# A change to a kernel

A Trainium2 kernel in Tile. Each change is traced through the code before it is run; then its result is given, and at the end why.

## The inputs

From the reference program:

~~~python
D_MODEL = 2048
BATCH = 1
SEQ = 128
DEPTH = 2
DEC_BATCH = 1
DEC_SEQ = 256
PAST_LEN = 128
GRID_W = 64
HEAD_DIM = 128
ROPE_QUARTER = HEAD_DIM // 4
ROPE_THETA = 10000.0
NORM_EPS = 1e-6
Q_BLOCK = 128
A_HEADS = 8
A_DK = 128
A_DV = 128
A_CHUNK = 32
A_W = A_HEADS * A_DV
B_HEADS = 8
B_KV_HEADS = 2
B_GROUP = B_HEADS // B_KV_HEADS
B_W = B_HEADS * HEAD_DIM
C_HEADS = 16
C_KV_HEADS = 4
C_GROUP = C_HEADS // C_KV_HEADS
C_W = C_HEADS * HEAD_DIM
WINDOW = 128
L0_SIZES = (A_HEADS * A_DK, A_HEADS * A_DK, A_HEADS * A_DK, A_W, A_W,
            B_W, B_KV_HEADS * HEAD_DIM, B_KV_HEADS * HEAD_DIM, B_W)
L0_IN = 3 * A_HEADS * A_DK + 2 * A_W + 2 * B_W + 2 * B_KV_HEADS * HEAD_DIM
L1_SIZES = (C_W, C_KV_HEADS * HEAD_DIM, C_KV_HEADS * HEAD_DIM, C_W)
L1_IN = 2 * C_W + 2 * C_KV_HEADS * HEAD_DIM
kernel_name = "hybrid_hgrn2_axialgqa_swa_prefix_dit_step"
_drawn_inputs = setup_inputs
def setup_inputs(seed: int = 0) -> dict:
    key = jax.random.key(seed)
    ks = jax.random.split(key, 32)
    D = D_MODEL
    def nrm(k, shape, s):
        return jax.random.normal(k, shape, jnp.float32) * s
    return {
        "x_prompt": nrm(ks[0], (BATCH, SEQ, D), 1.0),
        "x_sample": nrm(ks[1], (DEC_BATCH, DEC_SEQ, D), 1.0),
        "state_l0_hgrn": nrm(ks[2], (DEC_BATCH, 2, A_HEADS, A_DK, A_DV), 0.5),
        "cache_l0_k": nrm(ks[3], (DEC_BATCH, PAST_LEN, B_KV_HEADS, HEAD_DIM), 1.0),
        "cache_l0_v": nrm(ks[4], (DEC_BATCH, PAST_LEN, B_KV_HEADS, HEAD_DIM), 1.0),
        "cache_l1_k": nrm(ks[5], (DEC_BATCH, PAST_LEN, C_KV_HEADS, HEAD_DIM), 1.0),
        "cache_l1_v": nrm(ks[6], (DEC_BATCH, PAST_LEN, C_KV_HEADS, HEAD_DIM), 1.0),
        "c": nrm(ks[7], (DEC_BATCH, D), 1.0),
        "c_ctx": nrm(ks[8], (D,), 1.0),
        "lb_gamma": nrm(ks[9], (DEPTH + 1, 2, A_HEADS * A_DK), 0.1),
        "l0_norm": 1.0 + nrm(ks[10], (D,), 0.1),
        "l0_w_mod": nrm(ks[11], (D, 3 * D), D ** -0.5),
        "l0_b_mod": nrm(ks[12], (3 * D,), 0.02),
        "l0_w_in": nrm(ks[13], (D, L0_IN), D ** -0.5),
        "l0_w_out": nrm(ks[14], (A_W + B_W, D), (A_W + B_W) ** -0.5),
        "l0_a_onorm": 1.0 + nrm(ks[15], (A_DV,), 0.1),
        "l0_b_qnorm": 1.0 + nrm(ks[16], (HEAD_DIM,), 0.1),
        "l0_b_knorm": 1.0 + nrm(ks[17], (HEAD_DIM,), 0.1),
        "l1_norm": 1.0 + nrm(ks[18], (D,), 0.1),
        "l1_w_mod": nrm(ks[19], (D, 3 * D), D ** -0.5),
        "l1_b_mod": nrm(ks[20], (3 * D,), 0.02),
        "l1_w_in": nrm(ks[21], (D, L1_IN), D ** -0.5),
        "l1_w_out": nrm(ks[22], (C_W, D), C_W ** -0.5),
        "l1_c_qnorm": 1.0 + nrm(ks[23], (HEAD_DIM,), 0.1),
        "l1_c_knorm": 1.0 + nrm(ks[24], (HEAD_DIM,), 0.1),
        "l1_c_sink": nrm(ks[25], (C_HEADS,), 0.5),
    }
def setup_inputs(seed=0):
    import zlib
    import numpy as np
    out = dict(_drawn_inputs(seed))
    spreads = {}
    factors = {'state_l0_hgrn': 22.838,
     'cache_l0_k': 3.755,
     'cache_l0_v': 3.163,
     'l0_b_qnorm': 8.0,
     'l1_c_qnorm': 8.0,
     'l1_c_sink': 8.0}
    for name, (base, spread) in spreads.items():
        noise = np.random.default_rng([zlib.crc32(name.encode()), seed]).standard_normal(out[name].shape)
        drawn = base * np.exp(spread * noise) if base else spread * noise
        out[name] = jnp.asarray(drawn.astype(out[name].dtype))
    for name, factor in factors.items():
        out[name] = (out[name] * factor).astype(out[name].dtype)
    return out
~~~

## The kernel

This version passes the check below.

~~~python
from contextlib import ExitStack
import concourse.bass as bass
import concourse.tile as tile
from concourse import mybir
from concourse._compat import with_exitstack
F32 = mybir.dt.float32
F32R = mybir.dt.float32r
U8 = mybir.dt.uint8
AF = mybir.ActivationFunctionType
ALU = mybir.AluOpType
AX = mybir.AxisListType
P = 128
D = 2048
KT = D // P
T = 384
EPS = 1e-6
NEG = -1e30
BOOST = 100000
LATER = 0
RATE = 1.7
RATE1 = 0.7
RATE2 = 0.4
ON_PE = (0, 4, 1, 5)
START = ((0, 1), (1, 2), (2, 4), (4, 8), (8, 12), (12, 16))
C_ID, C_ONE, C_SCAN, C_SEL, C_ALL = 0, 128, 256, 640, 646
C_COS, C_SIN, C_ALL2 = 0, 256, 512
@with_exitstack
def trunk_kernel(ctx: ExitStack, tc: tile.TileContext, I, O):
    nc = tc.nc
    PSUM = bass.MemoryType.PSUM
    cpool = ctx.enter_context(tc.tile_pool(name="cpool", bufs=1))
    wpool = ctx.enter_context(tc.tile_pool(name="wpool", bufs=1))
    hpool = ctx.enter_context(tc.tile_pool(name="hpool", bufs=1))
    tpool = ctx.enter_context(tc.tile_pool(name="tpool", bufs=1))
    mpool = ctx.enter_context(tc.tile_pool(name="mpool", bufs=1))
    psm = ctx.enter_context(tc.tile_pool(name="psm", bufs=4, space=PSUM))
    psx = ctx.enter_context(tc.tile_pool(name="psx", bufs=4, space=PSUM))
    uid = [0]
    def nm(s):
        uid[0] += 1
        return f"{s}_{uid[0]}"
    def px():
        return psx.tile([P, 512], F32, tag="px", name=nm("px"))
    def t6(tag, dt=F32):
        return tpool.tile([P, 1536], dt, tag=f"t{tag}", name=nm(f"t{tag}"))
    def small(n, tag="sm", bufs=3):
        return mpool.tile([P, n], F32, tag=f"{tag}{n}", name=nm(tag), bufs=bufs)
    queue, due = [], []
    def later(n, f):
        while len(due) <= n:
            due.append([])
        due[n].append(f)
    def step():
        if due:
            for f in due.pop(0):
                f()
        while queue:
            try:
                next(queue[0])
                return
            except StopIteration:
                queue.pop(0)
    def drain():
        while queue or due:
            step()
    ct = cpool.tile([P, C_ALL], F32, name="ct")
    nc.sync.dma_start(ct, I["consts"])
    mk = cpool.tile([P, 4 * P], U8, name="mk")
    mkf = t6("K")[:, 0:4 * P]
    nc.scalar.dma_start(mkf, I["masks"])
    nc.vector.tensor_copy(mk, mkf)
    ident = ct[:, C_ID:C_ID + P]
    ones = ct[:, C_ONE:C_ONE + P]
    one1 = ct[:, C_ONE:C_ONE + 1]
    scanm = ct[:, C_SCAN:C_SCAN + T]
    sel, sel4 = ct[:, C_SEL:C_SEL + 2], ct[:, C_SEL + 2:C_SEL + 6]
    m_ge, m_le, m_gt, m_lt = (mk[:, i * P:(i + 1) * P] for i in range(4))
    nhalf = cpool.tile([P, 48], F32, name="nhalf")
    nc.vector.memset(nhalf, -0.5)
    def load_x(tag, g, eng):
        t = t6(tag).rearrange("p (b c) -> p b c", b=3)
        cs = slice(g * 512, (g + 1) * 512)
        eng.dma_start(t[:, 0, :], I["x_prompt"][0, :, cs])
        eng.dma_start(t[:, 1:3, :], I["x_sample"][0, :, cs].rearrange("(b p) c -> p b c", p=P))
        return t
    xs = [load_x("ABCD"[g], g, nc.sync) for g in range(4)]
    rowa = mpool.tile([P, P], F32, tag="p512", bufs=2, name="rowa")
    rowb = mpool.tile([P, P], F32, tag="p512", bufs=2, name="rowb")
    nc.scalar.dma_start(rowb[0:16, :], I["c_ctx"].rearrange("(k p) -> k p", p=P))
    nc.scalar.dma_start(rowb[16:32, :], I["c"][0].rearrange("(k p) -> k p", p=P))
    nc.scalar.dma_start(rowb[32:80, :], I["lb_gamma"].rearrange("i d (h p) -> (i d h) p", p=P))
    for l in range(2):
        nc.scalar.dma_start(rowa[64 * l:64 * l + 16, :], I[f"l{l}_norm"].rearrange("(k p) -> k p", p=P))
        nc.scalar.dma_start(rowa[64 * l + 16:64 * l + 64, :], I[f"l{l}_b_mod"].rearrange("(k p) -> k p", p=P))
    pt = px()
    nc.tensor.transpose(pt[:, 0:80], rowb[0:80, :], ident[0:80, 0:80])
    nc.tensor.transpose(pt[:, 128:256], rowa, ident)
    par = cpool.tile([P, 256], F32, name="par")
    nc.vector.tensor_copy(par[:, 0:80], pt[:, 0:80])
    nc.vector.tensor_copy(par[:, 128:256], pt[:, 128:256])
    gcol = [par[:, 128 + 64 * l:128 + 64 * l + 16] for l in range(2)]
    bcol = [par[:, 128 + 64 * l + 16:128 + 64 * l + 64] for l in range(2)]
    cs32 = cpool.tile([P, KT * 32], F32, name="cs32").rearrange("p (k c) -> p k c", k=KT)
    nc.vector.memset(cs32, 0.0)
    th = small(32)
    nc.scalar.activation(th, par[:, 0:32], AF.Tanh, scale=0.5)
    nc.vector.scalar_tensor_tensor(out=th, in0=th, scalar=1.0, in1=par[:, 0:32], op0=ALU.add, op1=ALU.mult)
    csil = cpool.tile([P, KT, 2], F32, name="csil")
    thv = th.rearrange("p (c k) -> p k c", c=2)
    nc.vector.tensor_scalar(out=csil, in0=thv, scalar1=0.5, scalar2=None, op0=ALU.mult)
    nc.vector.tensor_copy(cs32[:, :, 0:2], csil)
    lbg = par[:, 32:80].rearrange("p (i c) -> p i c", i=3)
    lbm = small(16)
    nc.vector.tensor_tensor(out=lbm, in0=lbg[:, 0], in1=lbg[:, 1], op=ALU.max)
    nc.vector.tensor_tensor(out=lbm, in0=lbm, in1=lbg[:, 2], op=ALU.max)
    lbe = mpool.tile([P, 3, 16], F32, tag="lbe", name="lbe")
    nc.vector.tensor_tensor(out=lbe, in0=lbg, in1=lbm.unsqueeze(1).broadcast_to([P, 3, 16]), op=ALU.subtract)
    nc.scalar.activation(lbe, lbe, AF.Exp)
    lbs = small(16)
    nc.vector.tensor_tensor(out=lbs, in0=lbe[:, 0], in1=lbe[:, 1], op=ALU.add)
    nc.vector.tensor_tensor(out=lbs, in0=lbs, in1=lbe[:, 2], op=ALU.add)
    lb = cpool.tile([P, 16], F32, name="lb")
    nc.vector.reciprocal(lbs, lbs)
    nc.vector.tensor_tensor(out=lb, in0=lbe[:, 0], in1=lbs, op=ALU.mult)
    onh = cpool.tile([P, P], F32, name="onh")
    nc.scalar.dma_start(onh, I["l0_a_onorm"].partition_broadcast(P))
    nc.vector.tensor_scalar(out=onh, in0=onh, scalar1=0.5, scalar2=None, op0=ALU.mult)
    nsink = cpool.tile([P, 16], F32, name="nsink")
    nc.scalar.dma_start(nsink, I["l1_c_sink"].partition_broadcast(P))
    sink = cpool.tile([P, 16], F32, name="sink")
    nc.vector.tensor_copy(sink, nsink)
    nc.vector.tensor_scalar(out=nsink, in0=nsink, scalar1=-1.0, scalar2=None, op0=ALU.mult)
    def swap(out, a, b):
        for i in range(2):
            nc.vector.tensor_tensor(out=out[..., i, :], in0=a[..., 1 - i, :], in1=b[..., i, :], op=ALU.mult)
    def quart(ap):
        return ap.rearrange("p (a two q) -> p a two q", two=2, q=32)
    def rope_tables(w, cosb, sinb):
        wb = apool.tile([P, P], F32, tag=f"wb_{w[-5:]}", name=nm("wb"))
        nc.gpsimd.dma_start(wb, I[w].partition_broadcast(P))
        cw = apool.tile([P, 2, P], F32, tag=f"cw_{w[-5:]}", name=nm("cw"))
        sw = apool.tile([P, 2, P], F32, tag=f"sw_{w[-5:]}", name=nm("sw"))
        for b in range(2):
            nc.vector.tensor_tensor(out=cw[:, b], in0=cosb[:, b], in1=wb, op=ALU.mult)
            swap(quart(sw[:, b]), quart(wb), quart(sinb[:, b]))
        return wb, cw, sw
    modc = [cpool.tile([P, 48, 2], F32, name=f"modc{l}") for l in range(2)]
    acol = [cpool.tile([P, KT, 2], F32, name=f"acol{l}") for l in range(2)]
    def w_view(w, k0, nk, c0, n=512):
        return w[k0 * P:(k0 + nk) * P, c0:c0 + n].rearrange("(k p) c -> p k c", p=P)
    def mod_cols(l, k0, nk, cp):
        like = (lambda a: a.rearrange("p (h b) c -> p h b c", h=2)) if len(cp.shape) == 4 else (lambda a: a)
        nc.vector.tensor_tensor(
            out=like(modc[l][:, k0:k0 + nk, :]), in0=cp,
            in1=like(bcol[l][:, k0:k0 + nk].unsqueeze(2).broadcast_to([P, nk, 2])), op=ALU.add)
        if KT <= k0 < 2 * KT:
            q = slice(k0 - KT, k0 - KT + nk)
            nc.vector.scalar_tensor_tensor(
                out=acol[l][:, q, :], in0=modc[l][:, k0:k0 + nk, :], scalar=1.0,
                in1=gcol[l][:, q].unsqueeze(2).broadcast_to([P, nk, 2]), op0=ALU.add, op1=ALU.mult)
    def mod_pe(l, k0, nk, tag, bufs, lag=False):
        n = nk * P
        k8 = 8 // nk
        ps = px()
        raws = []
        def products(i):
            for j in range(k8):
                kt = k8 * i + j
                nc.tensor.matmul(ps[32 * (j % 4):32 * (j % 4) + 32, 0:n], lhsT=cs32[:, kt, :], rhs=raws[i][:, j],
                                 start=(kt < 4), stop=(kt >= KT - 4))
        for i in range(2 * nk):
            raw = wpool.tile([P, k8, n], F32, tag=tag, bufs=bufs, name=nm("mraw"))
            nc.sync.dma_start(raw, w_view(I[f"l{l}_w_mod"], k8 * i, k8, k0 * P, n))
            raws.append(raw)
            if not lag:
                products(i)
            elif i:
                products(i - 1)
            if i < 2 * nk - 1:
                yield
        if lag:
            yield 0
            products(2 * nk - 1)
        ev = mpool.tile([P, 512], F32, tag="t2", bufs=3, name=nm("ev"))
        nc.scalar.copy(ev[:, 0:n], ps[:, 0:n])
        if lag:
            yield 0
        cp = px()
        for b in range(nk):
            nc.tensor.matmul(cp[:, 2 * b:2 * b + 2], lhsT=ev[:, b * P:b * P + P], rhs=sel, start=True, stop=True)
        mod_cols(l, k0, nk, cp[:, 0:2 * nk].rearrange("p (k c) -> p k c", c=2))
        yield
    def mod_acc(l, grp):
        w = I[f"l{l}_w_mod"]
        acc = mpool.tile([P, 2, 512], F32, tag="acc", name=nm("acc"))
        for k2 in range(8):
            raw = wpool.tile([P, 2, 512], F32, tag="mraw", bufs=2, name=nm("mraw"))
            nc.sync.dma_start(raw, w_view(w, 2 * k2, 2, grp * 512))
            for j in range(2):
                for c in range(2):
                    s = csil[:, 2 * k2 + j, c:c + 1]
                    if k2 == 0 and j == 0:
                        nc.vector.tensor_scalar(out=acc[:, c], in0=raw[:, j], scalar1=s, scalar2=None, op0=ALU.mult)
                    else:
                        nc.vector.scalar_tensor_tensor(out=acc[:, c], in0=raw[:, j], scalar=s, in1=acc[:, c],
                                                       op0=ALU.mult, op1=ALU.add)
            yield 0 if k2 == 7 else None
        return acc
    def mod_dve(l, grp):
        acc = yield from mod_acc(l, grp)
        ps = px()
        for j in range(4):
            nc.tensor.matmul(ps[32 * j:32 * j + 32, 0:256], lhsT=ones[:, 0:32],
                             rhs=acc[:, j % 2, 256 * (j // 2):256 * (j // 2) + 256], start=True, stop=True)
        ev = mpool.tile([P, 512], F32, tag="t2", bufs=3, name=nm("ev"))
        nc.scalar.copy(ev[:, 0:256], ps[:, 0:256])
        yield 0
        cp = px()
        for b in range(2):
            nc.tensor.matmul(cp[:, 4 * b:4 * b + 4], lhsT=ev[:, b * P:b * P + P], rhs=sel4, start=True, stop=True)
        mod_cols(l, 4 * grp, 4, cp[:, 0:8].rearrange("p (b h c) -> p h b c", b=2, h=2))
        yield
    gates = {}
    def mod_gate(l, g, tag):
        acc = yield from mod_acc(l, 8 + g)
        bb = mpool.tile([P, 512], F32, tag="t2", bufs=3, name=nm("bb"))
        c0 = 2 * D + 512 * g
        nc.gpsimd.dma_start(bb, I[f"l{l}_b_mod"][c0:c0 + 512].partition_broadcast(P))
        gb = t6(tag)[:, 0:1024].rearrange("p (c n) -> p c n", c=2)
        for c in range(2):
            ps = px()
            nc.tensor.matmul(ps, lhsT=ones, rhs=acc[:, c], start=True, stop=True)
            nc.vector.tensor_tensor(out=gb[:, c], in0=ps, in1=bb, op=ALU.add)
        gates[l, g] = gb
        yield
    def mod_any(l, grp):
        if grp in ON_PE:
            yield from mod_pe(l, 4 * grp, 2, "mraw", 2, True)
            yield from mod_pe(l, 4 * grp + 2, 2, "mraw", 2, True)
        else:
            yield from mod_dve(l, grp)
    background = []
    pump_state = [0.0, 0.0]
    def unit():
        while background:
            try:
                next(background[0])
                return
            except StopIteration:
                background.pop(0)
    def pump():
        pump_state[0] += pump_state[1]
        while pump_state[0] >= 1.0:
            unit()
            pump_state[0] -= 1.0
    def finish(key):
        while key not in gates and background:
            unit()
    def w_pieces(w, c0, q):
        for k2 in range(2):
            kt = 4 * q + 2 * k2
            with tc.high_priority(BOOST):
                raw = wpool.tile([P, 2, 512], F32, tag="raw", bufs=5, name=nm("raw"))
                nc.sync.dma_start(raw, w_view(w, kt, 2, c0))
                hi = wpool.tile([P, 2, 512], F32R, tag="whi", bufs=2, name=nm("whi"))
                nc.scalar.copy(hi, raw)
                lo = wpool.tile([P, 2, 512], F32R, tag="wlo", bufs=2, name=nm("wlo"))
                nc.vector.tensor_tensor(out=lo, in0=raw, in1=hi.bitcast(F32), op=ALU.subtract)
            yield kt, hi, lo
    def group(w, c0, hq, fm, after=None):
        nt = 4 if fm else 3
        ps = [psm.tile([P, 512], F32, tag="mm", name=nm("mm")) for _ in range(nt)]
        for q in range(4):
            hh, hl = hq[q]
            for kt, hi, lo in w_pieces(w, c0, q):
                for c in range(nt):
                    cs = slice(c * P, c * P + P)
                    for k in range(2):
                        kq = kt + k - 4 * q
                        if fm:
                            ops = ((hi[:, k, cs], hh[:, kq]), (hi[:, k, cs], hl[:, kq]), (lo[:, k, cs], hh[:, kq]))
                        else:
                            ops = ((hh[:, kq, cs], hi[:, k]), (hh[:, kq, cs], lo[:, k]), (hl[:, kq, cs], hi[:, k]))
                        for i, (a, b) in enumerate(ops):
                            nc.tensor.matmul(ps[c][:, 0:T] if fm else ps[c], lhsT=a, rhs=b,
                                             start=(kt + k == 0 and i == 0), stop=(kt + k == KT - 1 and i == 2))
                step()
                pump()
            if after is not None:
                after(q)
        return ps
    def group_a(w, c0, hq, after=None):
        return group(w, c0, hq, True, after)
    def group_b(w, c0, hq, after=None):
        return group(w, c0, hq, False, after)
    def hq_tiles(q):
        return [hpool.tile([P, 4, T], F32R, tag=f"h{s}{q}", name=nm(f"h{s}{q}")) for s in ("h", "l")]
    def sum_sq(ss, x, g):
        for b in range(3):
            junk = mpool.tile([P, 512], F32, tag="t2", bufs=3, name=nm("junk"))
            nc.scalar.activation(junk, x[:, b, :], AF.Square, accum_out=ss[:, b, g:g + 1])
    def turn_x(x, xt, copy):
        for k in range(4):
            ps = px()
            for b in range(3):
                nc.tensor.transpose(ps[:, b * P:b * P + P], x[:, b, k * P:k * P + P], ident)
            copy(xt[:, k, :], ps[:, 0:T])
    def rpow(out, ss, n, eps):
        nc.vector.tensor_scalar(out=out, in0=ss, scalar1=1.0 / n, scalar2=eps, op0=ALU.mult, op1=ALU.add)
        nc.gpsimd.tensor_tensor(out=out, in0=out, in1=nhalf[:, 0:out.shape[1]], op=ALU.pow)
    def rstd_row(ss):
        r = small(3)
        nc.vector.tensor_reduce(out=r, in_=ss, axis=AX.X, op=ALU.add)
        rpow(r, r, D, EPS)
        dg = mpool.tile([P, 3, P], F32, tag="t2", bufs=3, name=nm("dg"))
        for b in range(3):
            nc.vector.tensor_scalar(out=dg[:, b], in0=ident, scalar1=r[:, b:b + 1], scalar2=None, op0=ALU.mult)
        ps = px()
        nc.tensor.matmul(ps[:, 0:T], lhsT=ones, rhs=dg.rearrange("p b t -> p (b t)"), start=True, stop=True)
        rb = mpool.tile([P, T], F32, tag="rb", name=nm("rb"))
        nc.scalar.copy(rb, ps[:, 0:T])
        return rb
    CT = ((0, slice(0, P)), (1, slice(P, T)))
    def modulate(l, q, xt, rb, hq=None, ks=range(4)):
        hh, hl = hq_tiles(q) if hq is None else hq
        for k in ks:
            kt = 4 * q + k
            t = mpool.tile([P, T], F32, tag="ht", bufs=2, name=nm("ht"))
            for c, s in CT:
                a, b = acol[l][:, kt, c:c + 1], modc[l][:, kt, c:c + 1]
                nc.vector.scalar_tensor_tensor(out=t[:, s], in0=xt[:, k, s], scalar=a, in1=rb[:, s],
                                               op0=ALU.mult, op1=ALU.mult)
                nc.scalar.activation(hh[:, k, s], t[:, s], AF.Identity, bias=b)
                nc.vector.scalar_tensor_tensor(out=hl[:, k, s], in0=t[:, s], scalar=b,
                                               in1=hh[:, k, s].bitcast(F32), op0=ALU.add, op1=ALU.subtract)
        return hh, hl
    def split(dst, k, src):
        nc.scalar.copy(dst[0][:, k], src)
        nc.vector.tensor_tensor(out=dst[1][:, k], in0=src, in1=dst[0][:, k].bitcast(F32), op=ALU.subtract)
    RS = 1.0 / P
    def k_prep(l, kv, kh, vv, tabs, pool, ck, cv):
        wb, cw, sw = tabs
        n = kh * P
        ss = small(3 * kh)
        for b in range(3):
            for h in range(kh):
                junk = mpool.tile([P, 512], F32, tag="t2", bufs=3, name=nm("junk"))
                nc.scalar.activation(junk[:, 0:P], kv[:, b, h * P:h * P + P], AF.Square,
                                     accum_out=ss[:, b * kh + h:b * kh + h + 1])
        rpow(ss, ss, P, EPS)
        kc = pool.tile([P, 768], F32, tag="p", bufs=2, name=nm("ck"))
        nc.gpsimd.dma_start(kc[:, 0:n], ck[0].rearrange("s h d -> s (h d)"))
        for b in range(3):
            k3 = kv[:, b, 0:n].rearrange("p (h d) -> p h d", d=P)
            rb = ss[:, b * kh:(b + 1) * kh].unsqueeze(2).broadcast_to([P, kh, P])
            if b == 0:
                nc.vector.tensor_tensor(out=k3, in0=k3, in1=rb, op=ALU.mult)
                nc.vector.tensor_tensor(out=k3, in0=k3, in1=wb.unsqueeze(1).broadcast_to([P, kh, P]), op=ALU.mult)
            else:
                rope(kv[:, b, 0:n], kh, cw[:, b - 1], sw[:, b - 1])
                nc.vector.tensor_tensor(out=k3, in0=k3, in1=rb, op=ALU.mult)
        nc.gpsimd.dma_start(O[f"k{l}"][0].rearrange("s h d -> s (h d)"), kv[:, 0, 0:n])
        nc.gpsimd.dma_start(O[f"v{l}"][0].rearrange("s h d -> s (h d)"), vv[:, 0, :])
        kT = pool.tile([P, 4, 512], F32, tag="kT", name=nm("kT"))
        for h in range(kh):
            ps = px()
            for i, src in enumerate((kv[:, 1, :], kv[:, 2, :], kc, kv[:, 0, :])):
                nc.tensor.transpose(ps[:, i * P:i * P + P], src[:, h * P:h * P + P], ident)
            nc.scalar.copy(kT[:, h], ps)
        vc = pool.tile([P, 512], F32, tag="cv", name=nm("cv"))
        nc.gpsimd.dma_start(vc[:, 0:n], cv[0].rearrange("s h d -> s (h d)"))
        vs = [vv[:, 1, :], vv[:, 2, :], vc, vv[:, 0, :]]
        return kT, vs
    def rope(x, nh, cw, sw):
        x3 = x.rearrange("p (h d) -> p h d", d=P)
        t2 = mpool.tile([P, 512], F32, tag="t2", bufs=3, name=nm("t2"))
        xv = x.rearrange("p (h a two q) -> p h a two q", h=nh, two=2, q=32)
        tv = t2[:, 0:nh * P].rearrange("p (h a two q) -> p h a two q", h=nh, two=2, q=32)
        sv = sw.rearrange("p (a two q) -> p a two q", two=2, q=32).unsqueeze(1).broadcast_to([P, nh, 2, 2, 32])
        for i in range(2):
            nc.vector.tensor_tensor(out=tv[:, :, :, i, :], in0=xv[:, :, :, 1 - i, :], in1=sv[:, :, :, i, :], op=ALU.mult)
        nc.vector.tensor_tensor(out=x3, in0=x3, in1=cw.unsqueeze(1).broadcast_to([P, nh, P]), op=ALU.mult)
        nc.vector.tensor_tensor(out=x, in0=x, in1=t2[:, 0:nh * P], op=ALU.add)
    def q_prep(qr, tabs, tag):
        wb, cw, sw = tabs
        rs = small(12, "rs", 4)
        for b in range(3):
            for h in range(4):
                junk = mpool.tile([P, 512], F32, tag="t2", bufs=3, name=nm("junk"))
                nc.scalar.activation(junk[:, 0:P], qr[:, b, h * P:h * P + P], AF.Square,
                                     accum_out=rs[:, 4 * b + h:4 * b + h + 1])
        rpow(rs, rs, 1.0, P * EPS)
        nrs = small(12, "nrs", 4)
        nc.vector.tensor_scalar(out=nrs, in0=rs, scalar1=-1.0, scalar2=None, op0=ALU.mult)
        q3 = qr[:, 0, :].rearrange("p (h d) -> p h d", d=P)
        nc.vector.tensor_tensor(out=q3, in0=q3, in1=wb.unsqueeze(1).broadcast_to([P, 4, P]), op=ALU.mult)
        for b in (1, 2):
            rope(qr[:, b, :], 4, cw[:, b - 1], sw[:, b - 1])
        qT = t6(tag).rearrange("p (b c) -> p b c", b=3)
        for b in range(3):
            ps = px()
            for h in range(4):
                nc.tensor.transpose(ps[:, h * P:h * P + P], qr[:, b, h * P:h * P + P], ident)
            nc.scalar.copy(qT[:, b], ps)
        return qT, rs, nrs
    def attend(l, g, units, qT, rs, nrs, kT, vs, oT, pool, pttags):
        def scores(b, hs, ptt):
            n = P if b == 0 else T
            nh = len(hs)
            i = 4 * b + hs[0]
            p = pool.tile([P, 768], F32, tag="p", bufs=2, name=nm("p"))[:, 0:nh * n].rearrange("p (h k) -> p h k", h=nh)
            mx, nb, sm = (small(nh, t, 4) for t in ("mx", "nb", "sum"))
            ss = []
            if b == 0:
                s = px()
                for j, h in enumerate(hs):
                    nc.tensor.matmul(s[:, j * P:j * P + P], lhsT=qT[:, b, h * P:h * P + P],
                                     rhs=kT[:, g, 3 * P:4 * P], start=True, stop=True)
                    ss.append(s[:, j * P:j * P + P])
                nc.vector.tensor_reduce(out=mx, in_=s.rearrange("p (h k) -> p h k", h=4), axis=AX.X, op=ALU.max)
            else:
                for j, h in enumerate(hs):
                    s = px()
                    nc.tensor.matmul(s[:, 0:n], lhsT=qT[:, b, h * P:h * P + P], rhs=kT[:, g, 0:n], start=True, stop=True)
                    if l == 1:
                        nc.vector.copy_predicated(s[:, P:2 * P] if b == 1 else s[:, 0:P], m_gt if b == 1 else m_lt, neg)
                    nc.vector.tensor_reduce(out=mx[:, j:j + 1], in_=s[:, 0:n], axis=AX.X, op=ALU.max)
                    ss.append(s[:, 0:n])
            nc.vector.tensor_tensor(out=nb, in0=mx, in1=nrs[:, i:i + nh], op=ALU.mult)
            if l == 1:
                sk = slice(4 * g + hs[0], 4 * g + hs[0] + nh)
                nc.vector.tensor_tensor(out=nb, in0=nb, in1=nsink[:, sk], op=ALU.min)
            for j in range(nh):
                nc.scalar.activation(p[:, j], ss[j], AF.Exp, bias=nb[:, j:j + 1], scale=rs[:, i + j:i + j + 1],
                                     accum_out=sm[:, j:j + 1])
            if l == 1:
                nc.vector.tensor_tensor(out=nb, in0=nb, in1=sink[:, sk], op=ALU.add)
                nc.scalar.activation(nb, nb, AF.Exp)
                nc.vector.tensor_tensor(out=sm, in0=sm, in1=nb, op=ALU.add)
            nc.vector.tensor_scalar(out=sm, in0=sm, scalar1=2.0, scalar2=None, op0=ALU.mult)
            nc.vector.reciprocal(sm, sm)
            for j in range(nh):
                nc.scalar.activation(p[:, j], p[:, j], AF.Copy, scale=sm[:, j:j + 1])
            later(0, lambda: turn(b, hs, p, ptt))
            if hs[-1] == 3:
                later(1, lambda: values(b, ptt))
        def turn(b, hs, p, ptt):
            if b == 0:
                pp = px()
                for j in range(4):
                    nc.tensor.transpose(pp[:, j * P:j * P + P], p[:, j], ident)
                nc.scalar.copy(ptt[:, 0], pp)
                return
            for j, h in enumerate(hs):
                pp = px()
                for k in range(3):
                    nc.tensor.transpose(pp[:, k * P:k * P + P], p[:, j, k * P:k * P + P], ident)
                nc.scalar.copy(ptt[:, :, h * P:h * P + P], pp[:, 0:T].rearrange("p (k c) -> p k c", c=P))
        def values(b, ptt):
            ks = (3,) if b == 0 else (0, 1, 2)
            o = px()
            for j, kb in enumerate(ks):
                nc.tensor.matmul(o, lhsT=vs[kb][:, g * P:g * P + P], rhs=ptt[:, j], start=(j == 0), stop=(j == len(ks) - 1))
            nc.scalar.copy(oT[:, :, b * P:b * P + P], o.rearrange("p (h t) -> p h t", h=4))
        for b in units:
            ptt = t6(pttags[b % 2]).rearrange("p (k c) -> p k c", k=3)
            for hs in ((0, 1, 2, 3),) if b == 0 else ((0, 1), (2, 3)):
                scores(b, hs, ptt)
                yield
    def gate_fm(ps, out):
      with tc.high_priority(BOOST):
        nc.scalar.activation(out, ps, AF.Tanh, scale=0.5)
        nc.vector.scalar_tensor_tensor(out=out, in0=out, scalar=1.0, in1=ps, op0=ALU.add, op1=ALU.mult)
    ss0 = mpool.tile([P, 3, 4], F32, tag="ssx", name="ss0")
    xT = []
    for g in range(4):
        x = xs[g]
        sum_sq(ss0, x, g)
        xt = t6("EFGH"[g]).rearrange("p (k t) -> p k t", k=4)
        turn_x(x, xt, nc.vector.tensor_copy)
        xT.append(xt)
    rb0 = rstd_row(ss0)
    W0 = I["l0_w_in"]
    vt = [None, None]
    def fm_tile(tag):
        return t6(tag).rearrange("p (h t) -> p h t", t=T)
    def tm_tile(tag):
        return t6(tag).rearrange("p (b c) -> p b c", b=3)
    h0 = [hq_tiles(q) for q in range(4)]
    lf = [[fm_tile("AB"[g]) for g in range(2)], [fm_tile("CD"[g]) for g in range(2)]]
    qs = [fm_tile("KL"[g]) for g in range(2)]
    first = [(lf[0][0], 1024), (lf[1][0], 2048), (lf[0][1], 1536), (lf[1][1], 2560), (qs[0], 0), (qs[1], 512)]
    def start_group(acc, c0, k0, k1, copy):
        ps = [psm.tile([P, 512], F32, tag="mm", name=nm("mm")) for _ in range(4)]
        for kt in range(k0, k1, 2):
            n = min(2, k1 - kt)
            raw = wpool.tile([P, n, 512], F32, tag="mraw", bufs=2, name=nm("raw"))
            nc.sync.dma_start(raw, w_view(W0, kt, n, c0))
            hi = wpool.tile([P, n, 512], F32R, tag="whi", bufs=2, name=nm("whi"))
            nc.scalar.copy(hi, raw)
            lo = wpool.tile([P, n, 512], F32R, tag="wlo", bufs=2, name=nm("wlo"))
            nc.vector.tensor_tensor(out=lo, in0=raw, in1=hi.bitcast(F32), op=ALU.subtract)
            hh, hl = h0[kt // 4]
            for c in range(4):
                for k in range(n):
                    kq = kt % 4 + k
                    wh, wl = hi[:, k, c * P:c * P + P], lo[:, k, c * P:c * P + P]
                    nc.tensor.matmul(ps[c][:, 0:T], lhsT=wh, rhs=hh[:, kq], start=(kt + k == k0), stop=False)
                    nc.tensor.matmul(ps[c][:, 0:T], lhsT=wh, rhs=hl[:, kq], start=False, stop=False)
                    nc.tensor.matmul(ps[c][:, 0:T], lhsT=wl, rhs=hh[:, kq], start=False, stop=(kt + k == k1 - 1))
            yield
        for c in range(4):
            if copy:
                nc.scalar.copy(acc[:, c], ps[c][:, 0:T])
            else:
                nc.vector.tensor_tensor(out=acc[:, c], in0=acc[:, c], in1=ps[c][:, 0:T], op=ALU.add)
    def start_mod(k0, k1):
        for k in range(k0, k1, 2):
            n = min(2, k1 - k)
            yield from mod_pe(0, k, n, "raw", 5)
            yield from mod_pe(0, KT + k, n, "raw", 5)
            modulate(0, k // 4, xT[k // 4], rb0, h0[k // 4], range(k % 4, k % 4 + n))
    def start_products(k0, k1):
        for acc, c0 in first:
            yield from start_group(acc, c0, k0, k1, k0 == 0)
    phases = START
    for _ in start_mod(*phases[0]):
        pass
    for i, (k0, k1) in enumerate(phases):
        nxt, n_nxt = iter(()), 0
        if i + 1 < len(phases):
            k2, k3 = phases[i + 1]
            nxt, n_nxt = start_mod(k2, k3), 4 * (k3 - k2)
        n = len(first) * ((k1 - k0 + 1) // 2)
        done = 0
        for j, _ in enumerate(start_products(k0, k1)):
            while done < (j + 1) * n_nxt // n:
                next(nxt, None)
                done += 1
        for _ in nxt:
            pass
    for g in range(2):
        for d in range(2):
            e = lf[d][g]
            nc.vector.tensor_scalar(out=e, in0=e, scalar1=-1.0, scalar2=44.0, op0=ALU.mult, op1=ALU.min)
            nc.scalar.activation(e, e, AF.Exp)
    for g in range(2):
        th = fm_tile("EF"[g])
        nc.scalar.activation(th, qs[g], AF.Tanh, scale=0.5)
        nc.vector.scalar_tensor_tensor(out=qs[g], in0=th, scalar=1.0, in1=qs[g], op0=ALU.add, op1=ALU.mult)
    def evict_tm(ps, t):
        with tc.high_priority(BOOST):
            for b in range(3):
                nc.scalar.copy(t[:, b], ps[b])
    hg_ctx = ctx.enter_context(ExitStack())
    gpool = hg_ctx.enter_context(tc.tile_pool(name="hgpool", bufs=1))
    attz = [gpool.tile([P, 3, P], F32, name=f"attz{d}") for d in range(2)]
    for d in range(2):
        nc.vector.memset(attz[d], 0.0)
    sso = cpool.tile([P, 2, 3, 4], F32, name="sso")
    def log_f(g):
        for d in range(2):
            e = lf[d][g]
            l1 = fm_tile("E")
            for h in range(4):
                hd = d * 8 + 4 * g + h
                nc.scalar.activation(l1[:, h], e[:, h], AF.Ln, bias=one1, scale=lb[:, hd:hd + 1])
            nc.scalar.activation(e, e, AF.Ln, bias=one1)
            nc.vector.tensor_tensor(out=e, in0=l1, in1=e, op=ALU.subtract)
    def hgrn_heads(g):
        log_f(g)
        yield
        for h in range(4):
            hd = 4 * g + h
            s0 = gpool.tile([P, 2, P], F32, tag="s0", bufs=2, name=nm("s0"))
            nc.gpsimd.dma_start(s0, I["state_l0_hgrn"][0, :, hd].rearrange("s k v -> k s v"))
            dirs = []
            for d in range(2):
                dirs.append(hgrn_decay(g, h, d))
                yield
            hold = {}
            later(0, lambda g=g, h=h, dirs=dirs, hold=hold: hgrn_att(g, h, dirs, hold))
            later(1, lambda g=g, h=h, dirs=dirs, hold=hold, s0=s0: hgrn_state(g, h, dirs, hold, s0))
            later(2, lambda g=g, h=h, dirs=dirs, hold=hold, s0=s0: hgrn_out(g, h, dirs, hold, s0))
            yield
    def hgrn_decay(g, h, d):
        fs, sc = (0, 1) if d == 0 else (1, 0)
        hg = gpool.tile([P, 3, T], F32, tag="hg", bufs=2, name=nm("hg"))
        C, Kf, Em = (hg[:, i] for i in range(3))
        x = lf[d][g][:, h]
        if d == 0:
            nc.vector.tensor_tensor_scan(out=C, data0=scanm, data1=x, initial=0.0, op0=ALU.mult, op1=ALU.add)
        else:
            nc.vector.tensor_tensor_scan(out=C[:, ::-1], data0=scanm, data1=x[:, ::-1], initial=0.0,
                                         op0=ALU.mult, op1=ALU.add)
        nc.scalar.activation(Kf, x, AF.Exp)
        nc.scalar.activation(Kf, Kf, AF.Identity, bias=one1, scale=-1.0)
        C6 = C.rearrange("p (s t) -> p s t", t=64)
        ea = C6[:, :, 31:32] if d == 0 else C6[:, :, 32:33]
        nc.vector.tensor_tensor(out=x.rearrange("p (s t) -> p s t", t=64), in0=C6, in1=ea.broadcast_to([P, 6, 64]),
                                op=ALU.subtract)
        dd = small(18, "dd", 4).rearrange("p (s i) -> p s i", i=3)
        nc.scalar.activation(dd[:, :, 0:2], C6[:, :, 31::32] if d == 0 else C6[:, :, 0:33:32], AF.Exp)
        nc.scalar.activation(Em, x, AF.Exp, scale=-1.0)
        nc.scalar.activation(x, x, AF.Exp)
        x6 = x.rearrange("p (s t) -> p s t", t=64)
        nc.vector.tensor_copy(dd[:, :, 2:3], x6[:, :, 63:64] if d == 0 else x6[:, :, 0:1])
        dA, d64, dB = (dd[:, :, i:i + 1] for i in ((0, 1, 2) if d == 0 else (1, 0, 2)))
        Qr, Kr = C, Em
        nc.vector.scalar_tensor_tensor(out=Qr, in0=x, scalar=0.5, in1=qs[g][:, h], op0=ALU.mult, op1=ALU.mult)
        nc.vector.tensor_tensor(out=Kr, in0=Em, in1=Kf, op=ALU.mult)
        v4 = lambda a: a.rearrange("p (b s t) -> p b s t", s=2, t=64)
        b6 = lambda a, i: a.rearrange("p (b s) i -> p b s i", s=2)[:, :, i, :]
        Qx = x[:, 0:192].rearrange("p (b t) -> p b t", t=64)
        Kx = x[:, 192:384].rearrange("p (b t) -> p b t", t=64)
        Q128 = gpool.tile([P, 2, P], F32, tag="q128", bufs=3, name=nm("q128"))
        Q4 = Q128.rearrange("p b (s t) -> p b s t", s=2)
        K4 = Kf[:, 0:2 * P].rearrange("p (b s) -> p b s", b=2)
        K5 = K4.rearrange("p b (s t) -> p b s t", s=2)
        def mulb(out, a, f, n):
            nc.vector.tensor_tensor(out=out, in0=a, in1=f.broadcast_to([P, n, 64]), op=ALU.mult)
        kb = slice(0, 2) if d == 0 else slice(0, 3, 2)
        mulb(Qx, v4(Qr)[:, :, sc], b6(dA, sc), 3)
        mulb(Kx, v4(Kr)[:, :, fs], b6(dB, fs), 3)
        mulb(K5[:, :, sc], v4(Kr)[:, kb, sc], b6(dB, sc)[:, kb], 2)
        mulb(K5[:, :, fs], Kx[:, kb], b6(d64, sc)[:, kb], 2)
        mulb(Q4[:, :, fs], v4(Qr)[:, 1:3, fs], b6(dA, fs)[:, 1:3], 2)
        mulb(Q4[:, :, sc], Qx[:, 1:3], b6(d64, fs)[:, 1:3], 2)
        dt = small(1, "dt", 6)
        nc.vector.tensor_tensor(out=dt, in0=d64[:, 2 * (1 + d)], in1=d64[:, 2 * (1 + d) + 1], op=ALU.mult)
        return Qr, Kr, Qx, Kx, K4, Q128, dt
    def hgrn_att(g, h, dirs, hold):
        kt_ps = px()
        for d in range(2):
            fs, sc = (0, 1) if d == 0 else (1, 0)
            Qr, Kr, Qx, Kx, K4, Q128, dt = dirs[d]
            m1 = px()
            for b in range(3):
                bs = slice(b * P, b * P + P)
                nc.tensor.matmul(m1[:, bs], lhsT=Kr[:, bs], rhs=Qr[:, bs], start=True, stop=True)
            for b in range(3):
                o0 = b * P + 64 * sc
                nc.tensor.matmul(m1[64 * fs:64 * fs + 64, o0:o0 + 64], lhsT=Kx[:, b], rhs=Qx[:, b], start=True, stop=True)
            nc.vector.copy_predicated(attz[d], (m_ge, m_le)[d].unsqueeze(1).broadcast_to([P, 3, P]),
                                      m1[:, 0:T].rearrange("p (b t) -> p b t", b=3))
            for i in range(2):
                nc.tensor.transpose(kt_ps[:, (2 * d + i) * P:(2 * d + i) * P + P], K4[:, i], ident)
        hold["att"] = att = gpool.tile([P, 3, P], F32, tag="att", name=nm("att"))
        nc.vector.tensor_tensor(out=att, in0=attz[0], in1=attz[1], op=ALU.add)
        hold["k4t"] = k4t = gpool.tile([P, 4, P], F32, tag="k4t", name=nm("k4t"))
        nc.scalar.copy(k4t.rearrange("p i s -> p (i s)"), kt_ps)
    def hgrn_state(g, h, dirs, hold, s0):
        hc = slice(h * P, h * P + P)
        u = px()
        for i, b in enumerate((0, 1, 0, 2)):
            nc.tensor.matmul(u[:, i * P:i * P + P], lhsT=hold["k4t"][:, i], rhs=vt[g][:, b, hc], start=True, stop=True)
        uv = u.rearrange("p (d i v) -> p d i v", d=2, i=2)
        so = gpool.tile([P, 2, P], F32, tag="so", name=nm("so"))
        nc.scalar.copy(so, uv[:, :, 0])
        nc.gpsimd.dma_start(O["state"][0, :, 4 * g + h].rearrange("s k v -> k s v"), so)
        hold["s1"] = s1 = gpool.tile([P, 2, P], F32, tag="s1", name=nm("s1"))
        for d in range(2):
            nc.vector.scalar_tensor_tensor(out=s1[:, d], in0=s0[:, d], scalar=dirs[d][6], in1=uv[:, d, 1],
                                           op0=ALU.mult, op1=ALU.add)
    def hgrn_out(g, h, dirs, hold, s0):
        hc = slice(h * P, h * P + P)
        att, s1 = hold["att"], hold["s1"]
        o = px()
        for b in range(3):
            bs = slice(b * P, b * P + P)
            nc.tensor.matmul(o[:, bs], lhsT=att[:, b], rhs=vt[g][:, b, hc], start=True, stop=(b == 0))
            if b:
                f = b - 1
                nc.tensor.matmul(o[:, bs], lhsT=dirs[f][5][:, f], rhs=s0[:, f], start=False, stop=False)
                nc.tensor.matmul(o[:, bs], lhsT=dirs[1 - f][5][:, f], rhs=s1[:, 1 - f], start=False, stop=True)
        for b in range(3):
            junk = mpool.tile([P, 512], F32, tag="t2", bufs=3, name=nm("junk"))
            nc.scalar.activation(junk[:, 0:P], o[:, b * P:b * P + P], AF.Square, accum_out=sso[:, g, b, h:h + 1])
        nc.scalar.copy(vt[g][:, :, hc], o[:, 0:T].rearrange("p (b v) -> p b v", b=3))
    background += [mod_any(1, 4 * p + g) for g in range(4) for p in range(2)] + [mod_gate(0, g, "KL"[g]) for g in range(2)]
    pump_state[1] = RATE
    for g in range(2):
        vt[g] = tm_tile("GH"[g])
        evict_tm(group_b(W0, 3072 + 512 * g, h0), vt[g])
        queue.append(hgrn_heads(g))
    qr = []
    for g in range(2):
        qr.append(tm_tile("FM"[g]))
        evict_tm(group_b(W0, 5120 + 512 * g, h0), qr[g])
    kv0 = tm_tile("E")
    evict_tm(group_b(W0, 6144, h0), kv0)
    drain()
    hg_ctx.close()
    apool = ctx.enter_context(tc.tile_pool(name="apool", bufs=1))
    neg = apool.tile([P, P], F32, name="neg")
    nc.vector.memset(neg, NEG)
    def tables(l, q, k, tag):
        ct2 = t6(tag)[:, 0:512]
        nc.gpsimd.dma_start(ct2, I["consts2"])
        cosb = ct2[:, 0:256].rearrange("p (b d) -> p b d", b=2)
        sinb = ct2[:, 256:512].rearrange("p (b d) -> p b d", b=2)
        return rope_tables(q, cosb, sinb), rope_tables(k, cosb, sinb)
    oA, oB = [vt[0], vt[1]], [fm_tile("AB"[g]) for g in range(2)]
    def attention0():
        tabq, tabk = tables(0, "l0_b_qnorm", "l0_b_knorm", "K")
        yield
        kT, vs = k_prep(0, kv0, 2, kv0[:, :, 256:512], tabk, apool, I["cache_l0_k"], I["cache_l0_v"])
        yield
        for g in range(2):
            qT, rs, nrs = q_prep(qr[g], tabq, "KL"[g])
            yield
            yield from attend(0, g, (0, 1, 2), qT, rs, nrs, kT, vs, oB[g], apool, "CD")
    queue.append(attention0())
    o0 = [None] * 4
    def norm_oA(g):
        r = small(12)
        rpow(r, sso[:, g].rearrange("p b h -> p (b h)"), P, EPS)
        o4 = oA[g].rearrange("p b (h v) -> p (b h) v", h=4)
        nc.vector.tensor_tensor(out=o4, in0=o4, in1=r.unsqueeze(2).broadcast_to([P, 12, P]), op=ALU.mult)
    for g in range(2):
        norm_oA(g)
        ps = group_b(W0, 4096 + 512 * g, h0)
        G = tm_tile("FM"[g])
        for b in range(3):
            gate_fm(ps[b], G[:, b])
        for b in range(3):
            g4 = G[:, b].rearrange("p (h v) -> p h v", h=4)
            nc.vector.tensor_tensor(out=g4, in0=g4, in1=onh.unsqueeze(1).broadcast_to([P, 4, P]), op=ALU.mult)
        nc.vector.tensor_tensor(out=oA[g], in0=oA[g], in1=G, op=ALU.mult)
    def turn_oA(g):
        o0[g] = hq_tiles(g)
        for h in range(4):
            ps = px()
            for b in range(3):
                nc.tensor.transpose(ps[:, b * P:b * P + P], oA[g][:, b, h * P:h * P + P], ident)
            split(o0[g], h, ps[:, 0:T])
    def split_all(dst, src):
        for h in range(4):
            split(dst, h, src[:, h])
    def gate_heads(ps, o):
        gs = []
        for h in range(4):
            G = mpool.tile([P, T], F32, tag="ht", bufs=2, name=nm("gt"))
            gate_fm(ps[h][:, 0:T], G)
            nc.vector.tensor_tensor(out=o[:, h], in0=o[:, h], in1=G, op=ALU.mult)
    def after0(q):
        if q < 2:
            turn_oA(q)
        if q == 2:
            o0[2] = hq_tiles(2)
            split_all(o0[2], oB[0])
    gate_heads(group_a(W0, 6656, h0), oB[0])
    drain()
    gate_heads(group_a(W0, 7168, h0, after0), oB[1])
    o0[3] = hq_tiles(3)
    split_all(o0[3], oB[1])
    y1d = tc.dram_tile([T, D], F32, name="y1d")
    background += [mod_gate(0, g, "KL"[g % 2]) for g in range(2, 4)]
    pump_state[1] = RATE1
    ss1 = mpool.tile([P, 3, 4], F32, tag="ssx", name="ss1")
    yT = [fm_tile("EFGH"[g]) for g in range(4)]
    for g in range(4):
        x = load_x("CD"[g % 2], g, nc.gpsimd)
        ps = group_b(I["l0_w_out"], 512 * g, o0)
        finish((0, g))
        gb = gates[0, g]
        y = tm_tile("AB"[g % 2])
        for b in range(3):
            with tc.high_priority(BOOST):
                nc.vector.tensor_tensor(out=y[:, b], in0=ps[b], in1=gb[:, min(b, 1)], op=ALU.mult)
                nc.vector.tensor_tensor(out=y[:, b], in0=y[:, b], in1=x[:, b], op=ALU.add)
        nc.gpsimd.dma_start(y1d[:, 512 * g:512 * g + 512].rearrange("(b p) c -> p b c", p=P), y)
        sum_sq(ss1, y, g)
        if g < 3:
            later(0, lambda y=y, g=g: turn_x(y, yT[g], nc.scalar.copy))
        else:
            turn_x(y, yT[g], nc.vector.tensor_copy)
    rb1 = rstd_row(ss1)
    h1 = [modulate(1, q, yT[q], rb1) for q in range(4)]
    W1 = I["l1_w_in"]
    background += [mod_gate(1, g, "ABCK"[g]) for g in range(4)]
    pump_state[1] = RATE2
    tabq, tabk = tables(1, "l1_c_qnorm", "l1_c_knorm", "K")
    k1 = tm_tile("A")
    evict_tm(group_b(W1, 2048, h1), k1)
    v1 = tm_tile("M")
    evict_tm(group_b(W1, 2560, h1), v1)
    oC = [fm_tile("EFGH"[g]) for g in range(4)]
    kv1 = {}
    def prep1():
        kv1["k"], kv1["v"] = k_prep(1, k1, 4, v1, tabk, apool, I["cache_l1_k"], I["cache_l1_v"])
        yield
    def attention1(g, qr):
        qT, rs, nrs = q_prep(qr, tabq, "D")
        yield
        yield from attend(1, g, (0, 1, 2), qT, rs, nrs, kv1["k"], kv1["v"], oC[g], apool, "KL")
    queue.append(prep1())
    for g in range(4):
        qr = tm_tile("BC"[g % 2])
        evict_tm(group_b(W1, 512 * g, h1), qr)
        queue.append(attention1(g, qr))
    o1 = [None] * 4
    def after1(q):
        if q < 3:
            o1[q] = hq_tiles(q)
            split_all(o1[q], oC[q])
    for g in range(4):
        if g == 3:
            drain()
        gate_heads(group_a(W1, 3072 + 512 * g, h1, after1 if g == 3 else None), oC[g])
    o1[3] = hq_tiles(3)
    split_all(o1[3], oC[3])
    for g in range(4):
        y = tm_tile("DL"[g % 2])
        nc.gpsimd.dma_start(y, y1d[:, 512 * g:512 * g + 512].rearrange("(b p) c -> p b c", p=P))
        ps = group_b(I["l1_w_out"], 512 * g, o1)
        finish((1, g))
        gb = gates[1, g]
        for b in range(3):
            t = mpool.tile([P, 512], F32, tag="t2", bufs=3, name=nm("t2"))
            nc.vector.tensor_tensor(out=t, in0=ps[b], in1=gb[:, min(b, 1)], op=ALU.mult)
            nc.vector.tensor_tensor(out=y[:, b], in0=y[:, b], in1=t, op=ALU.add)
            cs = slice(512 * g, 512 * g + 512)
            dst = O["y_prompt"][0, :, cs] if b == 0 else O["y_sample"][0, (b - 1) * P:b * P, cs]
            nc.sync.dma_start(dst, y[:, b])
_INS = ['x_prompt', 'x_sample', 'state_l0_hgrn', 'cache_l0_k', 'cache_l0_v', 'cache_l1_k', 'cache_l1_v', 'c', 'c_ctx',
        'lb_gamma', 'l0_norm', 'l0_w_mod', 'l0_b_mod', 'l0_w_in', 'l0_w_out', 'l0_a_onorm', 'l0_b_qnorm', 'l0_b_knorm',
        'l1_norm', 'l1_w_mod', 'l1_b_mod', 'l1_w_in', 'l1_w_out', 'l1_c_qnorm', 'l1_c_knorm', 'l1_c_sink']
_OUTS = [("y_prompt", (1, 128, 2048)), ("y_sample", (1, 256, 2048)), ("state", (1, 2, 8, 128, 128)),
         ("k0", (1, 128, 2, 128)), ("v0", (1, 128, 2, 128)), ("k1", (1, 128, 4, 128)), ("v1", (1, 128, 4, 128))]
def _constants():
    import numpy as np
    t = np.zeros((P, C_ALL), np.float32)
    t[:, C_ID:C_ID + P] = np.eye(P)
    t[:, C_ONE:C_ONE + P] = 1.0
    t2 = np.zeros((P, C_ALL2), np.float32)
    t[:, C_SCAN:C_SCAN + T] = (np.arange(T) % 64 != 0).astype(np.float32)
    for c in range(2):
        t[c::32, C_SEL + c][:4] = 1.0
    for j in range(4):
        t[32 * j, C_SEL + 2 + j] = 1.0
    inv = (np.float32(10000.0) ** (-np.arange(32, dtype=np.float32) / np.float32(32))).astype(np.float32)
    pos = np.arange(256)
    ar = (pos // 64).astype(np.float32)[:, None] * inv
    ac = (pos % 64).astype(np.float32)[:, None] * inv
    ang = np.concatenate([ar, ar, ac, ac], axis=-1)
    sgn = np.where((np.arange(P) // 32) % 2 == 0, -1.0, 1.0).astype(np.float32)
    t2[:, C_COS:C_COS + 256] = np.cos(ang).reshape(2, P, P).transpose(1, 0, 2).reshape(P, 256)
    t2[:, C_SIN:C_SIN + 256] = (np.sin(ang) * sgn).reshape(2, P, P).transpose(1, 0, 2).reshape(P, 256)
    r, c = np.arange(P)[:, None], np.arange(P)[None, :]
    m = np.concatenate([c >= r, c <= r, c > r, c < r], axis=1).astype(np.float32)
    return t, t2, m
def _program(shapes):
    import concourse.bacc as _bacc
    nc = _bacc.Bacc("TRN2", target_bir_lowering=False, num_devices=1)
    I = {n: nc.dram_tensor(f"in_{n}_dram", s, d, kind="ExternalInput").ap() for n, (s, d) in shapes.items()}
    O = {n: nc.dram_tensor(f"out_{i}_dram", s, F32, kind="ExternalOutput").ap() for i, (n, s) in enumerate(_OUTS)}
    with tile.TileContext(nc) as tc:
        trunk_kernel(tc, I, O)
    return nc
def kernel(**inputs):
    import numpy as _np
    from concourse.bass_utils import run_bass_kernel_spmd as _run
    consts, consts2, masks = _constants()
    arrays = {f"in_{n}_dram": _np.ascontiguousarray(inputs[n]) for n in _INS}
    arrays["in_consts_dram"], arrays["in_consts2_dram"], arrays["in_masks_dram"] = consts, consts2, masks
    shapes = {n[3:-5]: (a.shape, mybir.dt.from_np(a.dtype)) for n, a in arrays.items()}
    r = _run(_program(shapes), [arrays], core_ids=[0])
    return tuple(r.results[0][f"out_{i}_dram"] for i in range(len(_OUTS)))
~~~

## The check

Each version is built for the chip and then run in the instruction-level simulator with its race detector on. The run must end, and the outputs must be finite and agree with the reference within bounds. A version can fail by a data race, a semaphore race, a deadlock, NaN or inf, wrong values, a read of memory that it has not written, or a refusal by the build. The simulator fills memory that was never written with NaN and refuses most reads of bytes that still belong to an earlier tile. Tile gives a tile its slot at its first write; tiles of one tag take their slots in the order in which the code first writes them, while other ready work may be reordered; a deadlock over slots is found when the kernel is built.

## Change 1, to the kernel above

~~~diff
--- before.py
+++ after.py
@@ -18,6 +18,7 @@
 BOOST = 100000
 LATER = 0
 RATE = 1.7
+RATE0 = 0.7
 RATE1 = 0.7
 RATE2 = 0.4
 ON_PE = (0, 4, 1, 5)
@@ -494,7 +495,7 @@
         ps = [psm.tile([P, 512], F32, tag="mm", name=nm("mm")) for _ in range(4)]
         for kt in range(k0, k1, 2):
             n = min(2, k1 - kt)
-            raw = wpool.tile([P, n, 512], F32, tag="mraw", bufs=2, name=nm("raw"))
+            raw = wpool.tile([P, n, 512], F32, tag="raw", bufs=5, name=nm("raw"))
             nc.sync.dma_start(raw, w_view(W0, kt, n, c0))
             hi = wpool.tile([P, n, 512], F32R, tag="whi", bufs=2, name=nm("whi"))
             nc.scalar.copy(hi, raw)
@@ -524,6 +525,8 @@
         for acc, c0 in first:
             yield from start_group(acc, c0, k0, k1, k0 == 0)
     phases = START
+    background += [mod_any(1, 4 * p + g) for g in range(4) for p in range(2)]
+    pump_state[1] = RATE0
     for _ in start_mod(*phases[0]):
         pass
     for i, (k0, k1) in enumerate(phases):
@@ -537,6 +540,7 @@
             while done < (j + 1) * n_nxt // n:
                 next(nxt, None)
                 done += 1
+            pump()
         for _ in nxt:
             pass
     for g in range(2):
@@ -677,7 +681,7 @@
             junk = mpool.tile([P, 512], F32, tag="t2", bufs=3, name=nm("junk"))
             nc.scalar.activation(junk[:, 0:P], o[:, b * P:b * P + P], AF.Square, accum_out=sso[:, g, b, h:h + 1])
         nc.scalar.copy(vt[g][:, :, hc], o[:, 0:T].rearrange("p (b v) -> p b v", b=3))
-    background += [mod_any(1, 4 * p + g) for g in range(4) for p in range(2)] + [mod_gate(0, g, "KL"[g]) for g in range(2)]
+    background += [mod_gate(0, g, "KL"[g]) for g in range(2)]
     pump_state[1] = RATE
     for g in range(2):
         vt[g] = tm_tile("GH"[g])
~~~

### Trace

1. The hunks in order.
- `RATE0 = 0.7`: a new pump rate.
- `start_group`: `raw` moves from tag `mraw` (2 slots) to tag `raw` (5 slots).
- Before `start_mod(*phases[0])`: the eight `mod_any(1, ...)` generators enter `background`, and the rate becomes 0.7.
- `pump()` is added per trip of the `start_products` loop.
- Before the `vt` groups: only the two `mod_gate(0, g, "KL"[g])` are appended. They write tags `tK` and `tL`, each with one slot.

2. Tag `raw`. Does a tile with more than 4 KiB per partition appear? `start_group` uses `[P, n, 512]` with n at most 2, so 4096 bytes. `mod_pe(0, ..., "raw", 5)` uses 8 x 128 or 4 x 256 floats, again 4096. `w_pieces` uses 2 x 512. The maximum is unchanged, and the buffer counts agree. Each use is a DMA followed by reads in the same trip, so no slot is held by work still unwritten. Closed.

3. Names. `background`, `pump`, `csil`, `cs32`, `sel`, `sel4`, `modc[1]`, `acol[1]`, `gcol` and `bcol` all exist and are written before `phases = START`. `acc` has one slot and one user at a time, because `unit()` runs only `background[0]`. Closed.

4. PSUM during the start phase. Can open `px` tiles exhaust four slots? `start_mod` keeps one accumulator across yields and the lagged `mod_pe` keeps one; a `cp` is finished at once. That is three at the most. In `products`, each 32-partition quadrant has its own accumulation group with a start at kt below 4, inside its own tile. The Trainium skill's PSUM page says groups in different quadrants are independent. Closed.

5. Units per generator.
- Lagged `mod_pe` with nk=2: three yields in the loop, one `yield 0`, another after `ev`, a final one: 6. A PE `mod_any` gives 12.
- `mod_dve`: 8 + 1 + 1 = 10.
- `mod_gate`: 8 in `mod_acc`, then its `t6(tag)` and first write, then a yield: 9.

Groups run 0, 4, 1, 5 (PE), then 2, 6, 3, 7: 48 + 40 = 88 units. Gate 0 writes `gb` in unit 97, gate 1 in unit 106. A `StopIteration` costs no unit, as the `while` goes on to the next generator.

6. Pumps in the start phase. Phase sizes 1, 1, 2, 4, 4, 4 give 1+1+1+2+2+2 = 9 pieces, times six accumulators = 54 pumps. 54 x 0.7 = 37.8: 37 units done, 0.8 carried. All lie inside the 88, so no gate has run yet.

7. Pumps afterwards at 1.7. Each `group` has 4 x 2 = 8 pumps. The two `vt`, two `qr` and the `kv0` groups are pumps 1 to 40. Gate 0 needs 97 - 37 = 60 more units: (60 - 0.8)/1.7 = 34.8, so pump 35, inside the `kv0` group. Gate 1 needs 69: 40.1, so pump 41. `drain()` calls `step()` only, so it moves neither.

8. Who uses `tK` around then? Before: `qs[0]`, last read in `hgrn_decay`. After: `queue.append(attention0())` follows `drain()`, and its first step, at piece 41, runs `tables(0, ..., "K")`, which writes `ct2 = t6("K")`. Step 43 runs `q_prep(qr[0], tabq, "K")`. So the code order of first writes in `tK` is now `qs[0]`, `gates[0,0]`, `ct2`, `qT`.

Before the change gate 0 came at 97/1.7 = 57.1, pump 58, whereas attention's last use of `tK` was issued by about step 48. The old order put the gate last.

9. Can `gates[0,0]` be released before `ct2` needs its slot? Its last reader is `in0=ps[b], in1=gb[:, min(b, 1)]` in the `l0_w_out` loop. That `ps` comes from `group_b(I["l0_w_out"], 0, o0)`, which reads `o0[2]` and `o0[3]`, split from `oB`. `oB` is written by `values` in `attend`, which needs `qT` and `kT`, whose rope used `cw`, `sw`, made from `ct2`. Therefore `ct2` waits for the gate's release, and that release waits for `ct2`. `tK` has `bufs=1`, and reordering other ready work does not alter first-write order within a tag. The cycle stands.

10. Gate 1 in `tL` at pump 41 likewise precedes `qT` for g=1, written at step 49, and its reader needs `oB[1]`: a second cycle of the same form.

11. Other places. `acol[1]` and `modc[1]` are complete before layer 1, since `finish((0, 0))` would run anything earlier in the list. No unwritten read appears.

12. Forecast: the slot cycle in `tK` is fixed by code order, with a margin of five pumps, and is certain on every schedule. The build should report a deadlock before any value can be compared.

Verdict before the run: it deadlocks (chance of passing: 4 in 100).

### Result

The version deadlocked.

~~~text
DeadlockException: Deadlock detected!
Tile tF_1056_5588 (needed by I-5589, InstActivation from kernel.py::473) is waiting for a slot of tag 'tF' of pool 'tpool' (bufs=1); all of that tag's slots are held by tF_675_3671.
Tile whi_1097_5752 (needed by I-5753, InstTensorCopy from kernel.py::267) is waiting for a slot of tag 'whi' of pool 'wpool' (bufs=2); all of that tag's slots are held by whi_1062_5608, whi_1087_5701.
Tile mm_1059_5604 (needed by I-5618, InstMatmult from kernel.py::286) is waiting for a slot of tag 'mm' of pool 'psm' (bufs=4); all of that tag's slots are held by mm_1058_5603, mm_943_5119, mm_944_5120, mm_945_5121.
Tile raw_1148_5994 (needed by I-5995, InstDMACopy from kernel.py::265) is waiting for a slot of tag 'raw' of pool 'wpool' (bufs=5); all of that tag's slots are held by raw_1096_5750, raw_1107_5798, raw_1119_5852, raw_1131_5904, raw_1143_5960.
Tile tK_949_5146 (needed by I-5147, InstDMACopy from kernel.py::703) is waiting for a slot of tag 'tK' of pool 'tpool' (bufs=1); all of that tag's slots are held by tK_906_4902.
Tile wb_1436_7812 (needed by I-7813, InstDMACopy from kernel.py::141) is waiting for a slot of tag 'wb_qnorm' of pool 'apool' (bufs=1); all of that tag's slots are held by wb_950_5148.
Tile wb_1439_7822 (needed by I-7823, InstDMACopy from kernel.py::141) is waiting for a slot of tag 'wb_knorm' of pool 'apool' (bufs=1); all of that tag's slots are held by wb_953_5158.
Tile cv_1537_8369 (needed by I-8370, InstDMACopy from kernel.py::372) is waiting for a slot of tag 'cv' of pool 'apool' (bufs=1); all of that tag's slots are held by cv_976_5247.
Tile acc_1311_7098 (needed by I-7101, InstTensorScalarPtr from kernel.py::204) is waiting for a slot of tag 'acc' of pool 'mpool' (bufs=1); all of that tag's slots are held by acc_1247_6688.
[cut]
~~~

## Trying a fix

Steps 7 to 10 found this fault. In the message, `tK_949_5146`, needed by the DMA at line 703, is `ct2`; its holder `tK_906_4902` is likely `gates[0,0]`. The gates must be queued behind attention's last use of `tK` and `tL`.

~~~diff
--- before.py
+++ after.py
@@ -682,5 +682,4 @@
             nc.scalar.activation(junk[:, 0:P], o[:, b * P:b * P + P], AF.Square, accum_out=sso[:, g, b, h:h + 1])
         nc.scalar.copy(vt[g][:, :, hc], o[:, 0:T].rearrange("p (b v) -> p b v", b=3))
-    background += [mod_gate(0, g, "KL"[g]) for g in range(2)]
     pump_state[1] = RATE
     for g in range(2):
@@ -754,4 +753,5 @@
             o0[2] = hq_tiles(2)
             split_all(o0[2], oB[0])
+    background += [mod_gate(0, g, "KL"[g]) for g in range(2)]
     gate_heads(group_a(W0, 6656, h0), oB[0])
     drain()
~~~

Attention runs in steps 41 to 55. The gates now start after pump 56, so gate 0 is written near pump 62 and gate 1 near pump 67, both behind every `qT` access and before `finish`. Gates 2 and 3 still enter an empty list. No pool grows. The remaining risk is a fault in the interleaved start phase that the deadlock hid, such as slot order in `raw`, `t2` or `px`. Chance of passing: 88 in 100.

The patched version passed the check.

The run confirms that the slot deadlock is gone and that the early layer-1 work runs without a fault in the check; the patched version was not run on a chip. The patch cures the fault by restoring the old order of first writes. It gives up background work between about pump 31 and pump 56, where the list is empty. "Must be queued behind attention's last use" is stricter than this cycle asks: each gate has to be first written after the `qT` of its tag, whose release does not need the gate. Queuing both gates just before the `norm_oA` loop would give that order, with writes at pumps 45 and 51, after steps 43 and 49; it was not run. Attention's last deferred `values` runs in step 56, not 55, which is still ahead of pump 57.

The holder needs no "likely". The names number the tiles in code order: `mm_943` to `mm_945` belong to the first `W0, 4096` group and `tK_949` is `ct2`. The only `t6("K")` between `qs[0]` and `ct2` is that of gate 0, so `tK_906_4902` is `gates[0,0]`.

## Why change 1 failed

The order rule is in the check's text: tiles of one tag are first written in the order of the code; and a one-slot tag passes on only when its holder is released. Before the change, all 88 layer-1 units ran at 1.7 per pump ahead of the gates. That backlog alone kept gate 0 behind attention; no dependency did.

On a chip. The build stops while the instructions are being ordered, so no program exists and nothing reaches a chip.

The trace in hindsight. Steps 7 to 9 decided it, and their counts recount.

Step 3 is false: "`modc[1]`, `acol[1]`, `gcol` and `bcol` all exist and are written before `phases = START`". `modc[1]` and `acol[1]` are only allocated there; `mod_cols` writes them from the background generators. The verdict did not rest on it.

Step 10's second cycle, in `tL`, follows from the code (pump 41 before step 49), but no `tL` line is printed in the cut message. The patched version does not have it: there gate 1 comes at pump 67. The failing run did not settle step 4, the `px` use; the patched version keeps those lines and passes.

To carry over. When background work that writes a one-slot tag is started earlier or paced by a new rate, recount the pump at which each of its tiles is first written and compare it with every other writer of that tag. If a reader of the tile depends on a later writer of the tag that needs its slot, the build deadlocks. Either the order must change, or one of the tiles needs another slot or tag. A tag with more slots meets the same fault once all of them are held by such tiles.
